# A change to a kernel

A Trainium2 kernel in raw Bass. Each change is traced through the code before it is run; then its result is given, and at the end why.

## The inputs

From the reference program:

~~~python
D_MODEL = 1024
BATCH = 1
SEQ = 512
DEPTH = 2
N_GROUPS = 4
GROUP_WIDTH = D_MODEL // N_GROUPS
D_MIX = N_GROUPS * GROUP_WIDTH
HEAD_DIM = 64
N_HEADS_G = GROUP_WIDTH // HEAD_DIM
RWKV_LORA = 32
RWKV_DECAY_SCALE = math.exp(-0.5)
RWKV_LNX_EPS = 64e-5
RWKV_IN = 3 * GROUP_WIDTH + 2 * RWKV_LORA
RWKV_COLS = RWKV_IN + GROUP_WIDTH
BRANCH_COLS = 4 * GROUP_WIDTH
W_IN_COLS = RWKV_COLS + 3 * BRANCH_COLS
CONV_WIDTH = 3
MOBA_BLOCK = 256
MOBA_TOPK = 3
MOBA_QBLOCK = 128
RET_CHUNK = 128
REL_BUCKETS = 32
REL_MAX_DIST = 128
NORM_EPS = 1e-6
kernel_name = "hymba_style_rwkv7_conv_moba_retnet_hybrid"
_drawn_inputs = setup_inputs
def setup_inputs(seed: int = 0) -> dict:
    key = jax.random.key(seed)
    ks = jax.random.split(key, 17)
    f32 = jnp.float32
    nrm = lambda k, shape: jax.random.normal(k, shape, f32)
    G, L = GROUP_WIDTH, RWKV_LORA
    return {
        "x": nrm(ks[0], (BATCH, SEQ, D_MODEL)),
        "norm_w": 1.0 + 0.02 * nrm(ks[1], (DEPTH, D_MODEL)),
        "w_in": nrm(ks[2], (DEPTH, D_MODEL, W_IN_COLS)) * D_MODEL ** -0.5,
        "w_out": nrm(ks[3], (DEPTH, D_MIX, D_MODEL)) * D_MIX ** -0.5,
        "rwkv_mu": jax.random.uniform(ks[4], (DEPTH, RWKV_IN), f32),
        "rwkv_w0": 0.5 * nrm(ks[5], (DEPTH, G)),
        "rwkv_w2": nrm(ks[6], (DEPTH, L, G)) * 0.5 * L ** -0.5,
        "rwkv_a0": 0.5 * nrm(ks[7], (DEPTH, G)),
        "rwkv_a2": nrm(ks[8], (DEPTH, L, G)) * 0.5 * L ** -0.5,
        "rwkv_k_k": 0.85 + 0.05 * nrm(ks[9], (DEPTH, G)),
        "rwkv_k_a": 1.0 + 0.05 * nrm(ks[10], (DEPTH, G)),
        "rwkv_r_k": 0.1 * nrm(ks[11], (DEPTH, N_HEADS_G, HEAD_DIM)),
        "rwkv_lnx_w": 1.0 + 0.02 * nrm(ks[12], (DEPTH, G)),
        "rwkv_lnx_b": 0.02 * nrm(ks[13], (DEPTH, G)),
        "conv_w": nrm(ks[14], (DEPTH, CONV_WIDTH, G)) * CONV_WIDTH ** -0.5,
        "rel_bias": 0.5 * nrm(ks[15], (REL_BUCKETS, N_HEADS_G)),
        "final_norm_w": 1.0 + 0.02 * nrm(ks[16], (D_MODEL,)),
    }
def setup_inputs(seed=0):
    import zlib
    import numpy as np
    out = dict(_drawn_inputs(seed))
    spreads = {}
    factors = {'rwkv_k_k': 8.0,
     'rwkv_lnx_w': 6.953,
     'rwkv_lnx_b': 6.882,
     'final_norm_w': 8.165,
     'rel_bias': 3.522}
    for name, (base, spread) in spreads.items():
        noise = np.random.default_rng([zlib.crc32(name.encode()), seed]).standard_normal(out[name].shape)
        drawn = base * np.exp(spread * noise) if base else spread * noise
        out[name] = __import__('jax').numpy.asarray(drawn.astype(out[name].dtype))
    for name, factor in factors.items():
        out[name] = (out[name] * factor).astype(out[name].dtype)
    return out
~~~

## The kernel

This version passes the check below. Parts that the changes do not touch are left out, as marked.

~~~python
import math
from contextlib import ExitStack
import numpy as np
import concourse.bass as bass
from concourse import mybir
F32 = mybir.dt.float32
F32R = mybir.dt.float32r
I32 = mybir.dt.int32
U8 = mybir.dt.uint8
ALU = mybir.AluOpType
ACT = mybir.ActivationFunctionType
AX_X = mybir.AxisListType.X
P = 128
DEPTH = 2
T = 512
D = 1024
G = 256
# ... lines 18 to 24 left out
LORA = 32
# ... lines 26 to 31 left out
RAW, HI, LO = 2, 4, 4
# ... lines 33 to 77 left out
    out, at = [], 0
# ... lines 79 to 81 left out
    return out
def unit_first(u):
    return sum(2 * len(PARTS[v % len(PARTS)]) for v in range(u))
# ... lines 85 to 94 stand in the diff
          ("block_rows", 2)]
    last = [("gate", "ret", 0), ("gate", "ret", 1)] + [("copy", j) for j in ("mq0", "mk0", "mq1", "mk1")] + [("gate", "moba", 0), ("gate", "moba", 1)]
    last += [("conv_c", 0), ("conv_c", 1), ("conv_h", 0), ("conv_h", 1), ("conv_b", 0), ("conv_b", 1), ("gate", "conv", 0), ("gate", "conv", 1)]
    slots = 2 * len(last)
    mid, after = [[] for _ in range(slots)], [[] for _ in range(slots)]
# ... lines 100 to 103 left out
    for i, step in [(INV0, ("inverse_x",)), (INV0, ("retain_past",)), (INV0, ("retain_out", 0)),
                    (INV0 + 1, ("inverse_y",)), (INV0 + 1, ("inverse_yt",)), (INV0 + 1, ("retain_out", 1)),
                    (INV0 + 2, ("corner_x",)), (INV0 + 3, ("corner_t",)), (9, ("ret_stat",)), (10, ("chunk_uw",)),
                    (11, ("chunk_gh",)), (17, ("chunk_y1",)), (21, ("ln_square",)), (22, ("ln_var",))]:
# ... lines 108 to 131 left out
        step, job = last[i // 2], project_name(last[i // 2])
# ... lines 133 to 152 left out
    layer = []
# ... lines 154 to 238 left out
def trunk_kernel(nc, x, norm_w, w_in, w_out, rwkv_mu, rwkv_w0, rwkv_w2, rwkv_a0, rwkv_a2, rwkv_k_k,
# ... lines 240 to 260 left out
    with ExitStack() as ctx:
        def sb(name, shape, dt=F32):
            return ctx.enter_context(nc.sbuf_tensor(name, shape, dt))
        bank = [ctx.enter_context(nc.psum_tensor(f"bank{i}", [P, 512], F32)) for i in range(8)]
        XY = sb("x_or_y", [P, KT, T])
        act_hi = sb("act_hi", [P, KT, T], F32R)
        act_lo = sb("act_lo", [P, KT, T], F32R)
        w_raw = sb("w_raw", [P, RAW, KT, P])
        w_hi = sb("w_hi", [P, HI, KT, P], F32R)
        w_lo = sb("w_lo", [P, LO, KT, P], F32R)
        PG = 1040
        pages = sb("pages", [P, 25 * PG])
        cst = sb("constants", [P, N_CONST])
        lmask = sb("level_mask", [P, CH], U8)
# ... lines 275 to 281 stand in the diff
        stat_hi = sb("stat_hi", [P, 2, T], F32R)
        stat_lo = sb("stat_lo", [P, 2, T], F32R)
        mean_r = sb("head_mean_r", [P, P], F32R)
        units = sb("units", [P, 3])
        def page(i, n=1):
            return pages[:, i * PG:(i + n - 1) * PG + 1024]
        def pair(i):
            return page(i).rearrange("p (a t) -> p a t", a=2)
# ... lines 290 to 295 left out
        one, norm_eps, lnx_eps = (units[:, i:i + 1] for i in range(3))
# ... lines 297 to 299 left out
        WA = page(10)[:, 0:T]
# ... lines 301 to 304 left out
        rows = {n: page(i).rearrange("p (t c) -> p t c", t=NT)
# ... lines 306 to 308 left out
        Ti, TiT = (page(i).rearrange("p (s j c) -> p s j c", s=2, j=2 * HEADS) for i in (3, 5))
# ... lines 310 to 316 left out
        norm_row = page(10)[0:1]
        first_pair = pages[:, 0:2 * D].rearrange("p (k r c) -> p k r c", k=KT, r=2)
        par_rows = page(24)[0:N_ROWS, 0:DEPTH * P].rearrange("r (l c) -> r l c", l=DEPTH)
        mask_words = page(11)[:, 0:CH].bitcast(I32)
        A_blk, T_blk, TT_blk, AT_prod = (page(6)[:, 256 * i:256 * (i + 1)].rearrange("p (i j) -> p i j", i=BLK) for i in range(4))
# ... lines 322 to 327 stand in the diff
        UW = pages[:, 21 * PG:21 * PG + 2048].rearrange("p (m x i) -> p m x i", m=MATS, x=2)
        GT, HP, ST = (page(i).rearrange("p (a c i) -> p a c i", a=2, c=NCH) for i in (5, 3, 6))
        RSB = pair(1)
        PB, PT = pair(1), pair(10)
        Y1 = pair(24)
        y_chunks = page(24).rearrange("p (n c i) -> p n c i", c=2, i=CH)
        CU = pages[:, 23 * PG:24 * PG].rearrange("p (a t) -> p a t", a=2)
        CA = pair(12)
        RST = page(24).rearrange("p (a c i) -> p a c i", a=2, c=NCH)
        LNS, RY, RSQ = pair(11), pair(8), pair(24)
        sem = {}
        def s(name):
            if name not in sem:
                sem[name] = ctx.enter_context(nc.semaphore(name))
            return sem[name]
        bank_full = [s(f"bank{i}_full") for i in range(8)]
        bank_read = [s(f"bank{i}_read") for i in range(8)]
# ... lines 345 to 351 stand in the diff
            "conv_pad": 1, "wa_scaled": 1, "wa_mixed": 1, "v_centred": 1, "kk_high": 2, "kk_split": 2, "rkv_high": 2, "rkv_split": 2,
            "ret_high": 2, "ret_split": 2, "ln_high": 2, "ln_split": 2, "eye_set": 1, "half_used": 2, "half_split": 2,
        }
        def at(name, layer, n=None):
            return s(name), layer * SIGNALS[name] + (SIGNALS[name] if n is None else n)
# ... lines 357 to 359 left out
        def read(job, layer, n=None):
# ... lines 361 to 366 left out
        def head_rows(hh):
            return slice(64 * hh, 64 * hh + 64)
# ... lines 369 to 396 left out
        def _(sp):
            def load(dst, src, name):
                sp.dma_start(dst, src).then_inc(s(name), 16)
# ... lines 400 to 402 left out
            def load_weights(i):
                layer, j = divmod(i, n_stream)
                if i >= 2 + RAW:
                    sp.wait_ge(s("w_split"), i - RAW + 1)
# ... lines 407 to 424 left out
            load(cst[:, 0:a1], consts[:, 0:a1], "const_a")
# ... lines 426 to 431 left out
            load(par_rows[0:6], rws(rwkv_mu[:, 0:768], 6), "par_loaded")
            load(par_rows[6:7, :, 0:64], rwkv_mu[:, 768:832].rearrange("l (r c) -> r l c", r=1), "par_loaded")
            for r0, a in ((W0, rwkv_w0), (A0, rwkv_a0), (KKP, rwkv_k_k), (KAP, rwkv_k_a), (LNW, rwkv_lnx_w), (LNB, rwkv_lnx_b)):
                load(par_rows[r0:r0 + 2], rws(a, 2), "par_loaded")
            load(par_rows[RKP:RKP + 2], rwkv_r_k.rearrange("l (r h) n -> r l (h n)", r=2), "par_loaded")
            load(par_rows[CONVW:CONVW + 6], conv_w.rearrange("l j (p c) -> (j p) l c", p=2), "par_loaded")
            for i in range(2, 2 + RAW):
                load_weights(i)
# ... lines 440 to 448 stand in the diff
                return bass.AP(scratch.tensor, (2 * first + c) * PITCH, [[CH, CH], [2 * PITCH, n], [1, CH]])
            def clear_inverses():
                sp.wait_ge(s("zeros"), 1)
                for scratch in (t_scratch, tt_scratch):
                    load(scratch.rearrange("m x -> (m x)").rearrange("(q y) -> q y", q=P), zeros, "cleared")
            def blocks_out(layer):
                sp.wait_ge(*read("scores31", layer))
                for c in range(2):
                    load(chunk_rows(a_scratch, c, 0, MATS), SC[head_rows(c), :, 128:192], "a_out")
                sp.wait_ge(s("a_out"), 32 * (layer + 1))
                load(A_blk, blocks_of(a_scratch), "blocks_in")
            def inverses_back(layer):
                sp.wait_ge(*at("blocks_done", layer))
                sp.wait_ge(s("cleared"), 32)
                load(blocks_of(t_scratch), T_blk, "t_out")
                sp.wait_ge(*at("blocks_turned", layer))
                load(blocks_of(tt_scratch), TT_blk, "tt_out")
# ... lines 466 to 481 left out
            for layer in range(DEPTH):
# ... lines 483 to 508 left out
                if layer < DEPTH - 1:
# ... lines 510 to 512 left out
                    for t in range(NT):
                        sp.wait_ge(*read(f"o1_{t}", layer))
                        load(x_scratch[t], x_rows[:, t, :], "x_spill")
            for t in range(NT):
                for a in range(2):
                    sp.wait_ge(*at(f"h_rows{a}", DEPTH, t + 1))
# ... lines 519 to 521 left out
        def _(pool):
            pool.memset(zeros[:, 0:P], 0.0).then_inc(s("zero_block"), 1)
            for to, value in ((one, 1.0), (norm_eps, NORM_EPS), (lnx_eps, LNX_EPS)):
# ... lines 525 to 528 left out
            pool.wait_ge(s("units"), 3)
            n_stream = len(STREAM)
            for i in range(DEPTH * n_stream):
# ... lines 532 to 537 stand in the diff
                    if i >= HI and (a == 0 or halves_alone):
                        pool.wait_ge(*free(i, a))
                    if (i, a) == (1, 0):
                        pool.wait_ge(s("w_high_first"), 1)
                    elif high_on_pool(i):
                        pool.wait_ge(*raw_in(i, a))
                        pool.tensor_tensor(w_hi[:, i % HI, k, 0:n], raw, one.unsqueeze(2).to_broadcast([P, H, n]), ALU.mult).then_inc(s("w_high_pool"), 1)
# ... lines 545 to 547 left out
                    low = w_hi[:, i % HI, k, n:2 * n] if lora else w_lo[:, i % LO, k, :]
                    ins = pool.tensor_tensor(low, raw, w_hi[:, i % HI, k, 0:n].bitcast(F32), ALU.subtract)
# ... lines 550 to 553 left out
                ins.then_inc(s("w_split"), 1)
        @block.tensor
        def _(pe):
            mm = pe.matmul
            def begin(job, layer):
                b, nf, nr, _ = locate(job, layer)
                if nr > 0:
                    pe.wait_ge(bank_read[b], nr)
                return bank[b]
            def end(ins, job, layer):
                ins.then_inc(bank_full[locate(job, layer)[0]], 1)
# ... lines 565 to 585 left out
            for layer in range(DEPTH):
                in_quarters = set()
                def product(job, n):
                    i = layer * len(STREAM) + STREAM.index(job)
                    if n == 0:
                        if job == "ret_g0":
                            pe.wait_ge(*at("half_split", layer, 2))
                        else:
                            pe.wait_ge(s("w_split"), i + 1)
                        begin(job, layer)
                    if n == 4 and job == "ret_g0":
                        pe.wait_ge(s("w_split"), i + 1)
# ... lines 598 to 623 left out
                def k_part(job, first, ns):
# ... lines 625 to 627 left out
                    for n in ns:
                        if first == 0 and n == 0:
                            if layer == 0:
                                pe.wait_ge(s("w_half"), i + 1)
                            else:
                                pe.wait_ge(s("w_split"), i + 1)
                            begin(job, layer)
                        if first == 0 and n == 4 and layer == 0:
                            pe.wait_ge(s("w_split"), i + 1)
# ... lines 637 to 663 left out
                def wide(part, t):
                    i = layer * len(STREAM) + STREAM.index(WIDE[0])
                    if t == 0:
                        pe.wait_ge(s("w_split"), i + 3 + part)
# ... lines 668 to 679 left out
                def shift(job):
                    if job not in ("k0", "k1"):
                        project(job)
                def copy(job):
# ... lines 684 to 692 left out
                def split_mean(job, p):
                    b = begin(job, layer)
                    mm(b[:, :], mean_r[:, :], stat_hi[:, p, :], start=True, stop=False)
# ... lines 696 to 712 stand in the diff
                        split_mean(f"bonus{p}", p)
                def to_rows(what):
                    src = {"v": V, "kap": PI, "bet": TA, "alp": AR[:, 0], "rk": RK}[what]
                    for p in range(2):
# ... lines 717 to 722 left out
                        b = begin(f"rows_{what}{p}", layer)
                        for t in range(NT):
                            ins = pe.transpose(b[:, t * P:(t + 1) * P], src[:, p, t * P:(t + 1) * P], ident)
                        end(ins, f"rows_{what}{p}", layer)
                def scores(t):
# ... lines 728 to 967 left out
                def out_rows(q, ts):
# ... lines 969 to 971 left out
                    pe.wait_ge(s("w_split"), i + 1)
# ... lines 973 to 1014 left out
        def _(act):
# ... lines 1016 to 1023 left out
            for two in (0, 2):
                for t in (two, two + 1):
                    act.wait_ge(s(f"x_loaded{t}"), 16)
                    go(page(12), page(17 + t), ACT.Square, scale=D ** -0.5, accum_out=mean_sq[:, t:t + 1]).then_inc(s("x_mean"), 1)
# ... lines 1028 to 1031 left out
                if two == 0:
                    act.wait_ge(*raw_in(1, 0))
                    go(w_hi[:, 1, 0:KT // 2, :], raw_of(1, slice(0, KT // 2), P), ACT.Copy).then_inc(s("w_high_first"), 1)
            for l in range(DEPTH):
                act.wait_ge(*full(f"params{l}", -1))
                go(par[:, l, :], ps(f"params{l}", -1)[:, 0:N_ROWS], ACT.Copy).then_inc(done(f"params{l}", -1), 1)
            def tile_high(i, halves=(0, 1)):
                n = 2 * LORA if STREAM[i % len(STREAM)] == "wa" else P
                for a in halves:
                    act.wait_ge(*free(i, a))
                    act.wait_ge(*raw_in(i, a))
                    k = slice(a * KT // 2, (a + 1) * KT // 2)
                    go(w_hi[:, i % HI, k, 0:n], w_raw[:, i % RAW, k, 0:n], ACT.Copy).then_inc(s("w_high"), 1)
            def weight_high(job, layer):
                i = layer * len(STREAM) + (STREAM.index(HIGH_BEHIND[job]) if job in HIGH_BEHIND else STREAM.index(job) + HI)
                if i < DEPTH * len(STREAM) and not high_on_pool(i):
                    tile_high(i)
            for layer in range(DEPTH):
                def shift(job):
                    act.wait_ge(*full(job, layer))
                    dst = {"k": K, "r": R, "v": V}[job[0]][:, int(job[1]), :] if job != "wa" else WA
# ... lines 1053 to 1055 left out
                        act.wait_ge(s("derived"), 5)
                    if job == "wa":
                        go(WLOW, ps(job, layer)[n:2 * n, :], ACT.Copy).then_inc(done(job, layer), 1)
# ... lines 1059 to 1064 stand in the diff
                def kk_input():
                    for p in range(2):
                        act.wait_ge(*read(f"k{p}", layer))
                        if layer > 0:
                            act.wait_ge(*full(f"var{p}", layer - 1))
                        go(stat_hi[:, p, :], K[:, p, :], ACT.Square, scale=par[:, layer, KKP + p:KKP + p + 1]).then_inc(s("kk_high"), 1)
                        go(KN[:, p, :], K[:, p, :], ACT.Square, scale=par[:, layer, KKP + p:KKP + p + 1]).then_inc(s("kk_sq"), 1)
                def kk_norm():
                    for p in range(2):
                        act.wait_ge(*full(f"kk{p}", layer))
# ... lines 1075 to 1084 stand in the diff
                        for z, dst, c in (("zw", TH, HW0), ("za", TA, HA0)):
                            act.wait_ge(*full(f"{z}{p}", layer))
                            go(dst[:, p, :], ps(f"{z}{p}", layer)[:, :], ACT.Tanh, scale=0.5, bias=der[:, layer, c + p:c + p + 1])\
                                .then_inc(done(f"{z}{p}", layer), 1)
                def decay_exp():
                    for p in range(2):
                        act.wait_ge(*at("decay_sum", layer, p + 1))
# ... lines 1092 to 1094 left out
                def factors(part):
                    for p in range(2) if part == 2 else ():
                        act.wait_ge(*full(f"kk{p}", layer))
                        act.wait_ge(*at("rkv", layer, p + 1))
                        go(stat_hi[:, p, :], R[:, p, :], ACT.Copy).then_inc(s("rkv_high"), 1)
                def gate(group, p):
# ... lines 1101 to 1105 left out
                    go(XY[:, k, :], ps(job, layer)[:, :], ACT.Tanh, scale=0.5).then_inc(done(job, layer), 1)
# ... lines 1107 to 1110 left out
                def wide_out(t):
# ... lines 1112 to 1115 left out
                    if t == 0:
                        for p in range(2):
                            act.wait_ge(*read(f"bonus{p}", layer))
# ... lines 1119 to 1124 left out
                def copy(job):
# ... lines 1126 to 1136 left out
                    go(dst, ps(job, layer)[:, :], ACT.Copy).then_inc(done(job, layer), 1)
                    if job == "rk1":
# ... lines 1139 to 1141 left out
                def to_rows(what):
                    for p in range(2):
# ... lines 1144 to 1146 left out
                        if what == "alp":
                            for t in range(NT):
                                ins = go(BA[:, t * HEADS + 2 * p:t * HEADS + 2 * p + 2, 1, :],
                                         src[:, t * P:(t + 1) * P].rearrange("p (h n) -> p h n", h=2), ACT.Copy)
                            ins.then_inc(done(job, layer), 1)
                        else:
                            go(rows[what][:, :, p * P:(p + 1) * P], src.rearrange("p (t c) -> p t c", t=NT), ACT.Copy).then_inc(done(job, layer), 1)
                def inverse_eye():
# ... lines 1155 to 1161 stand in the diff
                    return ps(job, layer)[:, :].rearrange("p (j c) -> p j c", j=2 * HEADS)
                def inverse_y():
                    for g in range(2):
                        act.wait_ge(*full(f"y{BLK}_{g}", layer))
                        go(Ti[:, g], by_j(f"y{BLK}_{g}"), ACT.Copy).then_inc(done(f"y{BLK}_{g}", layer), 1)
                def inverse_yt():
                    act.wait_ge(*full(f"yt{BLK}_0", layer))
                    go(TiT[:, 0], by_j(f"yt{BLK}_0"), ACT.Copy).then_inc(done(f"yt{BLK}_0", layer), 1)
                    act.wait_ge(*full(f"yt{BLK}_1", layer))
                    go(TiT[head_rows(0), 1], by_j(f"yt{BLK}_1")[head_rows(1)], ACT.Copy)
                    go(TiT[head_rows(1), 1], by_j(f"yt{BLK}_1")[head_rows(0)], ACT.Copy).then_inc(done(f"yt{BLK}_1", layer), 1)
                def corner_t():
                    for c in range(2):
                        act.wait_ge(*full(f"corner_t{c}", layer))
                        b = ps(f"corner_t{c}", layer)[:, 0:256].rearrange("p (j c) -> p j c", j=2 * HEADS)
                        for odd in range(2):
                            ins = go(TiT[quarter_rows(c ^ odd, 0), c, :, 32:64], b[quarter_rows(odd, 0)], ACT.Copy)
# ... lines 1179 to 1187 left out
                def attend_turn(u):
                    w = sum(w for _, _, w in unit_blocks(u))
                    for hh in range(2):
                        act.wait_ge(*full(f"pt{u}_{hh}", layer))
                        go(PT[:, hh, 0:w], ps(f"pt{u}_{hh}", layer)[:, 0:w], ACT.Copy).then_inc(done(f"pt{u}_{hh}", layer), 1)
                def conv_b(p):
                    weight_high(f"cb{p}", layer)
                def conv_h(p):
# ... lines 1196 to 1198 left out
                    go(CA[:, p, :], CU[:, p, 0:T], ACT.Copy, scale=par[:, layer, CONVW + p:CONVW + p + 1]).then_inc(s("conv_tap"), 1)
                def conv_c(p):
# ... lines 1201 to 1203 left out
                    go(CU[:, p, 2:T + 2], ps(f"cc{p}", layer)[:, :], ACT.Copy).then_inc(done(f"cc{p}", layer), 1)
                    weight_high(f"cc{p}", layer)
                def chunk_b():
                    blocks = BA.rearrange("p (g o h) x i -> p o g h x i", o=2, h=HEADS)
                    for odd in range(2):
                        act.wait_ge(*full(f"b{odd}", layer))
                        go(blocks[:, odd, :, :, 0, :], ps(f"b{odd}", layer)[:, :].rearrange("p (g h c) -> p g h c", g=2, h=HEADS), ACT.Copy)\
                            .then_inc(done(f"b{odd}", layer), 1)
                def chunk_uw():
                    for t in range(NT):
                        act.wait_ge(*full(f"uw{t}", layer))
                        go(UW[:, t * HEADS:(t + 1) * HEADS, :, :],
                           ps(f"uw{t}", layer)[:, :].rearrange("p (m x i) -> p m x i", m=HEADS, x=2), ACT.Copy)\
                            .then_inc(done(f"uw{t}", layer), 1)
                    weight_high("mq1", layer)
                def chunk_y():
                    act.wait_ge(*at("y_ret", layer))
                    for c in range(2):
                        act.wait_ge(*full(f"y{c}", layer))
                        rows_to, rows_from = (slice(0, P), slice(0, P)) if c == 0 else (head_rows(0), head_rows(1))
                        go(y_chunks[rows_to, :, c, :], ps(f"y{c}", layer)[rows_from, :].rearrange("p (n i) -> p n i", i=CH), ACT.Copy)\
# ... lines 1225 to 1231 stand in the diff
                        act.wait_ge(*full(f"ret_state{c}", layer))
                        go(states[:, :, 0:NT - c, c, :], ps(f"ret_state{c}", layer)[:, :].rearrange("p (a t i) -> p a t i", a=2, i=N)[:, :, 0:NT - c], ACT.Copy)\
                            .then_inc(done(f"ret_state{c}", layer), 1)
                def retain_out(c):
                    def chunks(v):
                        return v.rearrange("p a (t x i) -> p a t x i", x=2, i=CH)[:, :, :, c, :]
                    for i in range(2):
                        act.wait_ge(*full(f"ret_y{i}", layer))
                        act.wait_ge(*full(f"bonus{i}", layer))
                    y = ps(f"ret_y{c}", layer)[:, :].rearrange("p (a t i) -> p a t i", a=2, i=CH)
                    go(chunks(stat_hi), y, ACT.Square).then_inc(s("ret_high"), 1)
                    go(chunks(RSQ), y, ACT.Square).then_inc(s("ret_sq"), 1)
                    if c == 0:
                        ins = go(chunks(RY), y, ACT.Copy)
                    else:
                        go(chunks(RY)[head_rows(0)], y[head_rows(1)], ACT.Copy)
# ... lines 1248 to 1253 left out
                def ln_square():
                    for p in range(2):
# ... lines 1256 to 1258 left out
                        go(stat_hi[:, p, :], Y1[:, p, :], ACT.Square).then_inc(s("ln_high"), 1)
                        go(LNS[:, p, :], Y1[:, p, :], ACT.Square).then_inc(s("ln_sq"), 1)
                def ln_var():
                    for p in range(2):
                        act.wait_ge(*full(f"var{p}", layer))
                        go(LNS[:, p, :], ps(f"var{p}", layer)[:, :], ACT.Sqrt, bias=lnx_eps).then_inc(done(f"var{p}", layer), 1)
# ... lines 1265 to 1268 left out
                def split_y(k):
# ... lines 1270 to 1278 left out
                    go(act_hi[:, k, :], XY[:, k, :], ACT.Copy).then_inc(s("y_hi"), 1)
# ... lines 1280 to 1286 left out
                def row_norm(t):
# ... lines 1288 to 1294 left out
                    go(h_rows(t, 0), h_rows(t, 0), ACT.Copy, scale=rms[:, t:t + 1]).then_inc(s("h_rows0"), 1)
# ... lines 1296 to 1310 left out
                run = dict(wide=wide, wide_out=wide_out, shift=shift, kk_input=kk_input, kk_norm=kk_norm, lora_tanh=lora_tanh, lora=lora, factors=factors,
# ... lines 1312 to 1314 left out
                           ln_square=ln_square, ln_scale=ln_scale, ln_var=ln_var, ret_root=ret_root, split_y=split_y, out=out, out_end=out_end)
# ... lines 1316 to 1319 left out
        def _(dve):
            tt, ts, stt = dve.tensor_tensor, dve.tensor_scalar, dve.scalar_tensor_tensor
# ... lines 1322 to 1332 left out
            def low(t, layer, halves=(0, 1)):
# ... lines 1334 to 1339 left out
            for two in (0, 2):
                for t in (two, two + 1):
                    invert_root(t, 0)
                    for a in range(2):
                        if t == 0:
                            dve.wait_ge(*full(f"nw{a}", -1))
                        stt(h_rows(t, a), half(17 + t, a), rms[:, t:t + 1], ps(f"nw{a}", -1)[:, :], ALU.mult, ALU.mult).then_inc(s(f"h_rows{a}"), 1)
                for t, a in ((0, 0), (1, 0), (0, 1), (1, 1)) if two == 0 else ((2, 0), (2, 1), (3, 0), (3, 1)):
                    low(t, 0, (a,))
            runs = bucket_runs()
            def bias_runs(part):
                if part == 0:
                    dve.wait_ge(s("bias_in"), 16)
                for bucket, start, stop in runs[part * len(runs) // 4:(part + 1) * len(runs) // 4]:
                    ins = dve.tensor_copy(bias_rows[:, :, start:stop], bias_table[:, bucket, :].unsqueeze(2).to_broadcast([P, HEADS, stop - start]))
                if part == 3:
                    ins.then_inc(s("bias_rows"), 1)
            for l in range(DEPTH):
                dve.wait_ge(*read(f"params{l}", -1))
            for c, n, src, a, b in ((MUC, 7, MU, -1.0, 1.0), (HW0, 2, W0, 0.5, 0.0), (HA0, 2, A0, 0.5, 0.0),
# ... lines 1360 to 1366 stand in the diff
                def pads():
                    dve.memset(Pd[:, :, :, 0:1], 1.0).then_inc(s("pads"), 1)
                def shift(job):
                    dve.wait_ge(*read(job, layer, 1))
                    dst = {"k": K, "r": R, "v": V}[job[0]][:, int(job[1]), :] if job != "wa" else WA
# ... lines 1372 to 1374 left out
                    if job == "wa":
                        tt(WSUM, b[0:n, :], WLOW, ALU.add).then_inc(done(job, layer), 1)
                        dve.wait_ge(*at("wa_scaled", layer))
                        stt(dst[0:n, 1:T], WSUM[:, 0:T - 1], par[0:n, layer, c:c + 1], dst[0:n, 1:T], ALU.mult, ALU.add)\
# ... lines 1379 to 1382 left out
                    stt(dst[0:n, 1:T], b[0:n, 0:T - 1], par[0:n, layer, c:c + 1], dst[0:n, 1:T], ALU.mult, ALU.add)\
# ... lines 1384 to 1386 left out
                def stat_low(what, square):
                    for p in range(2):
                        n = 2 if what == "ret" else p + 1
                        dve.wait_ge(*at(f"{what}_high", layer, n))
                        dve.wait_ge(*at({"kk": "kk_sq", "rkv": "rkv", "ret": "ret_sq", "ln": "ln_sq"}[what], layer, n))
                        tt(stat_lo[:, p, :], square[:, p, :], stat_hi[:, p, :].bitcast(F32), ALU.subtract).then_inc(s(f"{what}_split"), 1)
                def kk_input():
                    stat_low("kk", KN)
                    if layer == 0:
                        bias_runs(2)
                def kk_unit(p):
                    dve.wait_ge(*read(f"kk{p}", layer))
# ... lines 1399 to 1404 stand in the diff
                    link(ts(TH, TH, 1.0, None, ALU.add))
                    for p in range(2):
                        dve.tensor_tensor_scan(TH[:, p, :], const("chunk_reset"), TH[:, p, :], 0.0, ALU.mult, ALU.add).then_inc(s("decay_sum"), 1)
                def factors(part):
                    flat = Pd.rearrange("p a c t -> p (a c) t")
                    chunks = lambda v: v.rearrange("p a (c t) -> p (a c) t", t=CH)
                    def placed(to, a, b, name):
                        to, a, b = (v.rearrange("p (b o x) t -> p b o x t", o=2, x=2) for v in (chunks(to), a, b))
                        tt(to[:, :, 0], a[:, :, 0], b[:, :, 0], ALU.mult).then_inc(s(name), 1)
                        for x in range(2):
                            tt(to[:, :, 1, 1 - x], a[:, :, 1, x], b[:, :, 1, x], ALU.mult).then_inc(s(name), 1)
                    if part == 0:
                        for p in range(2):
                            dve.wait_ge(*read(f"za{p}", layer))
                        for p in range(2):
                            c = mark(ts(KF[:, p, :], TA[:, p, :], der[:, layer, KA2 + p:KA2 + p + 1], der[:, layer, KA1 + p:KA1 + p + 1], ALU.mult, ALU.add))
                        dve.wait_ge(*at("kk_unit", layer))
# ... lines 1422 to 1424 left out
                    elif part == 1:
                        dve.wait_ge(*at("decay_exp", layer))
                        dve.wait_ge(s("dve_step"), n_step[0])
                        stt(TA, TA, -0.5, PI, ALU.mult, ALU.mult).then_inc(s("beta"), 1)
                        dve.wait_ge(*at("beta", layer))
                        tt(PI, K, PI, ALU.mult).then_inc(s("kappa"), 1)
# ... lines 1431 to 1434 left out
                    else:
# ... lines 1436 to 1438 left out
                        for p in range(2):
                            stt(R[:, p, :], R[:, p, :], par[:, layer, RKP + p:RKP + p + 1], K[:, p, :], ALU.mult, ALU.mult).then_inc(s("rkv"), 1)
                        stat_low("rkv", R)
                def bonus():
                    for p in range(2):
                        dve.wait_ge(*full(f"bonus{p}", layer))
                        stt(R[:, p, :], ps(f"bonus{p}", layer)[:, :], 64.0, V[:, p, :], ALU.mult, ALU.mult).then_inc(done(f"bonus{p}", layer), 1)
                def gate(group, p):
# ... lines 1447 to 1449 left out
                    stt(XY[:, k, :], XY[:, k, :], 1.0, ps(job, layer)[:, :], ALU.add, ALU.mult).then_inc(done(job, layer), 1)
                def scores(t):
                    for hh in range(2):
                        job = f"scores{t}{hh}"
                        dve.wait_ge(*full(job, layer))
                        tt(SC[:, slot(t, hh):slot(t, hh) + 3:2, :], ps(job, layer)[:, :].rearrange("p (a c) -> p a c", a=2),
                           const("score_mask").unsqueeze(1).to_broadcast([P, 2, 256]), ALU.mult).then_inc(done(job, layer), 1)
# ... lines 1457 to 1487 left out
                def rotate(job):
# ... lines 1489 to 1498 left out
                    tt(dst, dst, raw, ALU.add).then_inc(s("rotated"), 1)
# ... lines 1500 to 1513 left out
                def attend_norm(u):
                    e, n_q = unit_first(u), len(unit_blocks(u))
                    for hh in range(2):
# ... lines 1517 to 1519 left out
                        for j, (_, c0, w) in enumerate(unit_blocks(u)):
                            pb, n = PB[:, hh, c0:c0 + w], 2 * hh + j
                            ts(pb, pb, row_scale[:, n:n + 1], None, ALU.mult).then_inc(s("prob_norm"), 1)
# ... lines 1523 to 1531 left out
                def conv_h(p):
                    dve.wait_ge(*full(f"ch{p}", layer))
                    dve.wait_ge(*read(f"cc{p}", layer))
                    tt(CU[:, p, 2:T + 2], CU[:, p, 2:T + 2], ps(f"ch{p}", layer)[:, :], ALU.mult).then_inc(done(f"ch{p}", layer), 1)
# ... lines 1536 to 1540 left out
                def conv_b(p):
                    dve.wait_ge(*full(f"cb{p}", layer))
                    tt(CA[:, p, :], CA[:, p, :], ps(f"cb{p}", layer)[:, :], ALU.mult).then_inc(done(f"cb{p}", layer), 1)
# ... lines 1544 to 1589 left out
                def wide_out(t):
# ... lines 1591 to 1593 left out
                    tt(rows["rv"][:, t, :].rearrange("p (h n) -> p h n", h=HEADS), ps(f"wide{t}", layer)[:, c:c + G].rearrange("p (h n) -> p h n", h=HEADS),
                       decay[:, t, :].unsqueeze(2).to_broadcast([P, HEADS, N]), ALU.mult).then_inc(done(f"wide{t}", layer), 1)
# ... lines 1596 to 1610 left out
                def centre_v():
# ... lines 1612 to 1615 left out
                    stt(by_head, v_sum[:, :].unsqueeze(2).to_broadcast([P, MATS, N]), -1.0 / N, by_head, ALU.mult, ALU.add).then_inc(s("v_centred"), 1)
# ... lines 1617 to 1643 left out
                def ln_scale(p):
                    dve.wait_ge(s("dve_step"), n_step[0])
                    y = Y1[:, p, :]
                    tt(y, y, LNS[:, p, :], ALU.mult).then_inc(s("ln_scaled"), 1)
# ... lines 1648 to 1651 left out
                def split_y(k):
                    dve.wait_ge(*at("y_hi", layer, Y_ORDER.index(k) + 1))
                    tt(act_lo[:, k, :], XY[:, k, :], act_hi[:, k, :].bitcast(F32), ALU.subtract).then_inc(s("y_split"), 1)
                def add_out(a, t):
                    dve.wait_ge(*full(f"o{a}_{t}", layer))
                    dve.wait_ge(s(f"x_back{t}"), 16 * (layer + 1))
                    tt(XY[:, 2 * t + a, :], XY[:, 2 * t + a, :], ps(f"o{a}_{t}", layer)[:, :], ALU.add).then_inc(done(f"o{a}_{t}", layer), 1)
                def out(q):
# ... lines 1660 to 1664 left out
                    for t in ROW_ORDER:
                        dve.wait_ge(*read(f"o0_{t}", layer))
                        tt(h_rows(t, 0), XY[:, 2 * t, :], norm_next[:, 0:T], ALU.mult).then_inc(s("h_weighted"), 1)
                    dve.wait_ge(*at("sq_first", layer))
                    ts(sq_base, first_sq, NORM_EPS, None, ALU.add).then_inc(s("sq_base"), 1)
                def row_norm(t):
                    invert_root(t, layer + 1)
                    dve.wait_ge(*read(f"o1_{t}", layer))
                    stt(h_rows(t, 1), XY[:, 2 * t + 1, :], rms[:, t:t + 1], norm_next[:, T:2 * T], ALU.mult, ALU.mult).then_inc(s("h_rows1"), 1)
                def out_end():
                    turned = layer < DEPTH - 1
# ... lines 1676 to 1678 left out
                    if turned:
                        low(0, layer + 1)
                    row_norm(1)
                    add_out(1, 2)
                    if turned:
                        low(1, layer + 1)
                    row_norm(2)
                    add_out(1, 3)
                    row_norm(3)
                    if turned:
# ... lines 1689 to 1695 stand in the diff
                           wide_out=wide_out, retain_sum=retain_sum, retain_scores=retain_scores, centre_v=centre_v, ret_stat=ret_stat, ret_recip=ret_recip, ret_finish=ret_finish,
                           ln_recip=ln_recip, ln_scale=ln_scale, rwkv_finish=rwkv_finish, split_y=split_y,
                           out=out, out_end=out_end, decay_exp=pads)
# ... lines 1699 to 1754 left out
~~~

## The check

Each version is built for the chip and then run in the instruction-level simulator with its race detector on. The run must end, and the outputs must be finite and agree with the reference within bounds. A version can fail by a data race, a semaphore race, a deadlock, NaN or inf, wrong values, a read of memory that it has not written, or a refusal by the build. The simulator fills memory that was never written with NaN and refuses most reads of bytes that still belong to an earlier tile.

## Change 1, to the kernel above

~~~diff
--- before.py
+++ after.py
@@ -85,10 +85,10 @@
 def layer_steps():
     s = [("k_pair",)]
     s += [("shift", "k0"), ("shift", "k1"), ("kk_input",), ("shift", "wa"), ("shift", "r0"), ("kk_square",),
-          ("kk_norm",), ("kk_unit", 0), ("lora_tanh",), ("shift", "r1"), ("kk_unit", 1), ("lora",), ("shift", "v0"), ("decay_scan",), ("shift", "v1"),
+          ("kk_norm",), ("kk_unit", 0), ("lora_tanh",), ("shift", "r1"), ("lora_low",), ("kk_unit", 1), ("shift", "v0"), ("lora",), ("decay_scan",), ("shift", "v1"),
           ("decay_exp",), ("factors", 0), ("gate", "rwkv", 0), ("factors", 1), ("gate", "rwkv", 1), ("factors", 2)]
-    s += [("copy", "rq0"), ("copy", "rq1"), ("bonus",), ("rotate", "rq0"),
-          ("copy", "rk0"), ("rotate", "rq1"), ("scores", 0), ("scores", 1), ("copy", "rk1"), ("rotate", "rk0"), ("to_rows", "v"), ("scores", 2),
+    s += [("copy", "rq0"), ("copy", "rq1"), ("rotate", "rq0"),
+          ("copy", "rk0"), ("rotate", "rq1"), ("bonus",), ("scores", 0), ("scores", 1), ("copy", "rk1"), ("rotate", "rk0"), ("to_rows", "v"), ("scores", 2),
           ("scores", 3), ("wide", 0, 0), ("wide", 0, 1), ("rotate", "rk1"), ("wide", 0, 2), ("wide", 0, 3),
           ("to_rows", "kap"), ("to_rows", "bet"), ("block_rows", 0), ("wide", 1, 0), ("wide", 1, 1), ("wide_out", 0), ("wide_out", 1),
           ("to_rows", "alp"), ("block_rows", 1), ("wide", 1, 2), ("wide", 1, 3), ("wide_out", 2), ("centre_v",), ("wide_out", 3), ("to_rows", "rk"),
@@ -275,7 +275,7 @@
         bias = sb("bias", [P, HEADS, T])
         par = sb("params", [P, DEPTH, N_ROWS])
         der = sb("params_derived", [P, DEPTH, N_DER])
-        lora_w = sb("lora_w", [4 * LORA, DEPTH, P])
+        lora_w = sb("lora_w", [3 * LORA, 2, DEPTH, G], F32R)
         small = sb("small", [P, 36])
         w_end = sb("chunk_decay", [P, 2, NCH])
         v_sum = sb("v_sum", [P, MATS])
@@ -322,6 +322,7 @@
         zeros = pages[:, 9 * PG:10 * PG]
         eps_page = page(10)
         norm_next = page(2)
+        lora_raw = page(2)[0:3 * LORA].rearrange("p (z l c) -> p z l c", z=2, l=DEPTH)
         row_sum, row_scale, row_max = small[:, 0:4], small[:, 4:8], small[:, 20:24]
         mean_sq, root, rms = small[:, 8:12], small[:, 12:16], small[:, 16:20]
         first_sq, sq_base = small[:, 28:32], small[:, 32:36]
@@ -345,7 +346,7 @@
         SIGNALS = {
             "root": NT, "rms": NT, "h_rows0": NT, "h_rows1": NT, "h_hi": 2 * NT, "out_used": len(OUT_EARLY),
             "sq_first": NT, "sq_base": 1, "sq_last": NT, "h_weighted": NT,
-            "kk_sq": 2, "kk_unit": 2, "lora_in": 2, "lora_copied": 1, "decay_sum": 2,
+            "kk_sq": 2, "kk_unit": 2, "lora_in": 2, "lora_high": 4, "lora_bent": 1, "decay_sum": 2,
             "decay_exp": 4, "beta": 1, "kappa": 1, "alpha": 3, "rho": 3, "rkv": 2, "pads": 1, "blocks_done": 1, "blocks_turned": 1, "ret_prefix": 1, "ret_inner": 1, "conv_tap": 2, "ln_scaled": 2, "ln_affine": 2,
             "rotated": 4, "logit_max": 16, "prob": 16, "prob_norm": 16, "first_state": 1, "ln_sq": 2,
             "ret_sq": 2, "ret_root": 2, "y_hi": KT, "y_split": KT, "y_conv": 2, "y_ret": 2, "y_rwkv": 2,
@@ -440,9 +441,9 @@
             load(bias_table, rel_bias.partition_broadcast(P), "bias_in")
             load(cst[:, a1:], consts[:, a1:], "const_b")
             load(mask_words, level_masks, "const_b")
-            for p in range(2):
-                for r, w in ((2 * p, rwkv_w2), (2 * p + 1, rwkv_a2)):
-                    load(lora_w[r * LORA:(r + 1) * LORA], w[:, :, p * P:(p + 1) * P].rearrange("l k c -> k l c"), "const_b")
+            for r in range(3):
+                for z, w in enumerate((rwkv_w2, rwkv_a2)):
+                    load(lora_raw[r * LORA:(r + 1) * LORA, z], w.rearrange("l k c -> k l c"), "lora_loaded")
             def blocks_of(scratch):
                 return bass.AP(scratch.tensor, 0, [[BLK * CH + BLK, P], [CH, BLK], [1, BLK]])
             def chunk_rows(scratch, c, first, n):
@@ -532,6 +533,17 @@
                 halves_alone = STREAM[i % n_stream] in (WIDE[-1], "ret_g0")
                 lora = STREAM[i % n_stream] == "wa"
                 n = 2 * LORA if lora else P
+                if i == 6:
+                    pool.wait_ge(s("lora_loaded"), 16 * 6)
+                    for z in range(2):
+                        pool.tensor_tensor(lora_w[:, z], lora_raw[:, z], one[0:3 * LORA].unsqueeze(2).to_broadcast([3 * LORA, DEPTH, G]), ALU.mult).then_inc(s("lora_weight"), 1)
+                if i == 7:
+                    pool.wait_ge(s("lora_weight"), 2)
+                    pool.wait_ge(s("w_split"), i)
+                    low = slice(LORA, 2 * LORA)
+                    for z in range(2):
+                        pool.tensor_tensor(lora_w[low, z], lora_raw[low, z], lora_w[low, z].bitcast(F32), ALU.subtract).then_inc(s("lora_weight"), 1)
+                    pool.wait_ge(s("lora_weight"), 4)
                 for a in range(2):
                     k = slice(a * H, (a + 1) * H)
                     raw = raw_of(i, k, n)
@@ -696,17 +708,19 @@
                     end(mm(b[:, :], mean_r[:, :], stat_lo[:, p, :], start=False, stop=True), job, layer)
                 def kk_square():
                     if layer == 0:
-                        pe.wait_ge(s("const_b"), 16 * 6)
+                        pe.wait_ge(s("const_b"), 16 * 2)
                         pe.wait_ge(s("mean_r"), 1)
                     for p in range(2):
                         pe.wait_ge(*at("kk_split", layer, p + 1))
                         split_mean(f"kk{p}", p)
                 def lora():
-                    pe.wait_ge(*at("lora_in", layer))
-                    for p in range(2):
-                        for z, r0 in (("zw", 2 * p * LORA), ("za", (2 * p + 1) * LORA)):
-                            b = begin(f"{z}{p}", layer)
-                            end(mm(b[:, :], lora_w[r0:r0 + LORA, layer, :], WA[r0:r0 + LORA, :], start=True, stop=True, tile_position=(r0, 0)), f"{z}{p}", layer)
+                    if layer == 0:
+                        pe.wait_ge(s("lora_weight"), 4)
+                    for p in range(2):
+                        for z, name in enumerate(("zw", "za")):
+                            pe.wait_ge(*at("lora_in", layer, 2 - z))
+                            b = begin(f"{name}{p}", layer)
+                            end(mm(b[:, :], lora_w[:, z, layer, p * P:(p + 1) * P], stat_hi[0:3 * LORA, z, :], start=True, stop=True), f"{name}{p}", layer)
                 def bonus():
                     for p in range(2):
                         pe.wait_ge(*at("rkv_split", layer, p + 1))
@@ -1059,6 +1073,8 @@
                         act.wait_ge(*read(job, layer))
                         go(dst[0:n], WSUM, ACT.Identity, scale=der[0:n, layer, c:c + 1]).then_inc(s("wa_scaled"), 1)
                     else:
+                        if job == "v0" and layer == 0:
+                            act.wait_ge(s("lora_weight"), 4)
                         go(dst[0:n], ps(job, layer)[0:n, :], ACT.Identity, scale=der[0:n, layer, c:c + 1]).then_inc(done(job, layer), 1)
                     if job != "r0":
                         weight_high(job, layer)
@@ -1075,10 +1091,12 @@
                         go(KN[:, p, :], ps(f"kk{p}", layer)[:, :], ACT.Sqrt, scale=64.0).then_inc(done(f"kk{p}", layer), 1)
                 def lora_tanh():
                     act.wait_ge(*at("wa_mixed", layer))
-                    go(WA[2 * LORA:4 * LORA], WA[0:2 * LORA], ACT.Copy).then_inc(s("lora_copied"), 1)
-                    act.wait_ge(*at("lora_copied", layer))
-                    for r0 in (0, 2 * LORA):
-                        go(WA[r0:r0 + LORA], WA[r0:r0 + LORA], ACT.Tanh).then_inc(s("lora_in"), 1)
+                    go(WA[0:LORA], WA[0:LORA], ACT.Tanh).then_inc(s("lora_bent"), 1)
+                    for z in (1, 0):
+                        if z == 0:
+                            act.wait_ge(*at("lora_bent", layer))
+                        for r in range(2):
+                            go(stat_hi[r * LORA:(r + 1) * LORA, z, :], WA[z * LORA:(z + 1) * LORA], ACT.Copy).then_inc(s("lora_high"), 1)
                     weight_high("r0", layer)
                 def lora():
                     for p in range(2):
@@ -1155,7 +1173,7 @@
                     if layer > 0:
                         act.wait_ge(s("x_spill"), 16 * NT * layer)
                     else:
-                        act.wait_ge(s("const_b"), 16 * 6)
+                        act.wait_ge(s("const_b"), 16 * 2)
                     go(Xe.rearrange("p s j c -> p (s j) c"), const("eye64").unsqueeze(1).to_broadcast([P, 4 * HEADS, CH]), ACT.Copy)\
                         .then_inc(s("eye_set"), 1)
                 def by_j(job):
@@ -1225,7 +1243,7 @@
                             .then_inc(done(f"y{c}", layer), 1)
                 def retain_state():
                     if layer == 0:
-                        act.wait_ge(s("const_b"), 16 * 6)
+                        act.wait_ge(s("const_b"), 16 * 2)
                     act.wait_ge(*at("rotated", layer))
                     states = RST.rearrange("p a (t x) i -> p a t x i", x=2)
                     for c in range(2):
@@ -1360,7 +1378,7 @@
                                     (KA2, 2, KAP, 0.5, 0.0), (KA1, 2, KAP, -0.5, 1.0)):
                 ts(der[:, :, c:c + n], par[:, :, src:src + n], a, b, ALU.mult, ALU.add).then_inc(s("derived"), 1)
             dve.wait_ge(s("derived"), 5)
-            dve.wait_ge(s("const_b"), 16 * 6)
+            dve.wait_ge(s("const_b"), 16 * 2)
             link(dve.tensor_copy(lmask[:, :], mask_words))
             dve.tensor_copy(mean_r[:, :], head_mean).then_inc(s("mean_r"), 1)
             for layer in range(DEPTH):
@@ -1399,6 +1417,11 @@
                     link(ts(KN[:, p, :], KN[:, p, :], 1e-12, None, ALU.max))
                     link(dve.reciprocal(KN[:, p, :], KN[:, p, :]))
                     stt(KN[:, p, :], K[:, p, :], par[:, layer, KKP + p:KKP + p + 1], KN[:, p, :], ALU.mult, ALU.mult).then_inc(s("kk_unit"), 1)
+                def lora_low():
+                    for z in (1, 0):
+                        dve.wait_ge(*at("lora_high", layer, 4 - 2 * z))
+                        r = slice(z * LORA, (z + 1) * LORA)
+                        tt(stat_hi[2 * LORA:3 * LORA, z, :], WA[r], stat_hi[r, z, :].bitcast(F32), ALU.subtract).then_inc(s("lora_in"), 1)
                 def decay_scan():
                     for p in range(2):
                         dve.wait_ge(*read(f"zw{p}", layer))
@@ -1689,7 +1712,7 @@
                         low(2, layer + 1)
                         low(3, layer + 1)
                 run = dict(shift=shift, kk_input=kk_input, ret_low=lambda: stat_low("ret", RSQ),
-                           ln_square=lambda: stat_low("ln", LNS), kk_unit=kk_unit, decay_scan=decay_scan, factors=factors, bonus=bonus,
+                           ln_square=lambda: stat_low("ln", LNS), kk_unit=kk_unit, lora_low=lora_low, decay_scan=decay_scan, factors=factors, bonus=bonus,
                            gate=gate, scores=scores, block_rows=block_rows, inverse_x=inverse_x, corner_x=corner_x, rotate=rotate,
                            attend_scores=attend_scores, attend_norm=attend_norm, attend_out=attend_out, conv_c=conv_c, conv_h=conv_h, conv_taps=conv_taps, conv_b=conv_b,
                            conv_out=conv_out, chunk_gh=chunk_gh, chunk_h=chunk_h, queries=queries, chain=chain, chunk_y=chunk_y,
~~~

### Trace

1. The hunks, in order:
   - `layer_steps`: `lora_low` added after `r1`, `lora` moved behind `v0`, `bonus` moved behind `("rotate", "rq1")`.
   - `lora_w`: [128, 2, 128] F32 becomes [96, 2, 2, 256] F32R.
   - `lora_raw`: a new view of `page(2)`.
   - `SIGNALS`: `lora_high` 4, `lora_bent` 1; `lora_copied` goes.
   - SP: six loads on `lora_loaded`. Four `const_b` loads go.
   - Pool: rounding at i=6, residual at i=7, on `lora_weight`.
   - PE: K=96 products from `stat_hi`.
   - ACT: wait before `v0`; `lora_tanh` fills `stat_hi`.
   - ACT, DVE and PE: `const_b` waits drop from 96 to 32.
   - DVE: `lora_low`, and its entry in `run`.

2. Space. `lora_w` grows from 1024 to 4096 bytes per partition, by 3072. `N_CONST` is left out, so the total cannot be formed. The visible large tensors are `pages` 104000, `XY` and the two `act` tensors 49152, `w_raw` 8192, `w_hi` and `w_lo` 32768, `bias` 8192, `stat_*` 8192 and `mean_r` 512, together 211008. With `lora_w` this is 215104, against 224 KiB = 229376 active. The Trainium skill (SBUF) puts about 208 KiB as usable after descriptor scratch, yet the old visible sum plus the constants already exceeds it. The reservation in this build cannot be read off, so a small residual risk stays.

3. `const_b` count. The remaining loads are `cst[:, a1:]` and `mask_words`: 2 x 16 = 32. Each printed waiter (PE `kk_square`, ACT `inverse_eye`, `retain_state`, DVE setup) now uses `16 * 2`. No printed waiter remains at 96. `lora_loaded` gets 3 x 2 = 6 loads, 96, and Pool waits `16 * 6`: all of them, so no partial count is used.

4. Shapes. `page(2)[0:96]` has 1024 columns = 2 x 2 x 256. A load's destination is [32, 2, 256] and its source `l k c -> k l c` is [32, 2, 256]. On Pool, `one[0:96].unsqueeze(2)` is [96,1,1], broadcast to [96,2,256], which matches `lora_w[:, z]`. All operands are SBUF, legal for Pool.

5. Who else owns page 2 early? `first_pair` covers columns 0 to 2047, while page 2 begins at 2080. The x pages are 17 and up, `norm_row` and `eps_page` are page 10, the masks page 11. The next occupant appears to be V: the added `if job == "v0" and layer == 0: act.wait_ge(s("lora_weight"), 4)` guards it. V's page line is left out. `norm_next` is loaded in left-out lines. Printed lines show no earlier writer.

6. Pool residual. At i=7, `lora_weight` >= 2 orders both rounding writes ahead. `low` is rows 32..63: raw minus rounded, in place with the same pattern. The final count is 4. Rows 0..31 and 64..95 keep the rounded weight. Can the wait on `w_split` >= 7 stick? Pool itself has incremented once for each of i=0..6, giving 7. It closes.

7. Does ACT's wait for `lora_weight` 4 close a cycle? Pool must finish i=6. That needs raw tile 6, which SP loads after `w_split` >= 6-2+1 = 5; the high part of tile 6; and the slot freed by product 2. By `STREAM.index(job) + HI` tile 6's high part sits behind stream item 2, apparently `wa`, whose ACT shift is ahead of `v0`. `weight_high("r1")` asks for tile 8, whose raw load needs `w_split` >= 7, reached when i=6 ends and before the i=7 block needs anything from ACT. Nothing in Pool's path awaits `v0`. `STREAM` itself is left out, but the printed path has no cycle.

8. ACT `lora_tanh`. Tanh writes WA rows 0..31 and raises `lora_bent`. For z=1, rows 32..63 are copied to `stat_hi` rows 0..31 and 32..63, giving `lora_high` 1, 2. For z=0 the wait on `lora_bent` precedes two copies, 3, 4. Rows read by z=1 are disjoint from the tanh's. The separate wait matters, as the skill treats same-engine read after write as needing a semaphore.

9. May ACT overwrite `stat_hi` yet? PE read it for `kk0` and `kk1`. `kk_norm` precedes `lora_tanh` on ACT and waits `full(kk0)` and `full(kk1)`. DVE's `stat_low("kk")` reads came before those products through `kk_split`. Closed, in layer 1 too, as the counts are per layer.

10. DVE `lora_low`. z=1 waits `lora_high` 2 and reads WA[32:64] with `stat_hi[32:64, 1]`; z=0 waits 4 and reads WA[0:32] with `stat_hi[0:32, 0]`. The two SBUF inputs share a quadrant each time, so the hang of two inputs in different quadrants (the Trainium skill, VectorE) does not arise. Output rows are 64..95. `lora_in` rises to 1, then 2. In layer 1 the waits are 4+2=6 and 4+4=8. All right.

11. PE `lora`. `zw` waits `lora_in` 2, `za` waits 1: right, since z=1 comes first. The sum over 96 rows is Wh·Ah + Wl·Ah + Wh·Al, the expected three-term split. Rows 0..31, 32..63 and 64..95 are each written before use: weights by `lora_weight` 4, activations by `lora_in`, which follows `lora_high`. The output is 512 fp32, one bank. Both operands are F32R and start at partition 0, so dropping `tile_position` fits.

12. Next writer of `stat_hi`: ACT `factors(2)`. ACT's `lora` waited `full` of zw0, za0, zw1, za1, so PE's reads ended. It rewrites all 128 rows. WA on page 10: its last readers are ACT and DVE, both before `lora_in`, and any later owner ordered behind the z products is ordered behind them.

13. Reordered steps. On PE `v0` now comes before `lora`. ACT and DVE drain `v0` independently of the z jobs, and DVE `decay_scan` comes after its `v0` shift. `bonus` later: `stat_hi` and `stat_lo` keep R's parts until `ret_high`, which waits `full(bonus)`; `wide_out` waits `read(bonus)`. Could `rk0`'s copy or a rotation land on R or V? The destinations are in left-out lines. The bank table is apparently derived from the step list; its code is left out too.

14. Forecast: no printed line leads to a failure. The riskiest new access is the `lora_raw` staging in page 2, closed by `lora_weight` >= 4 ahead of the `v0` write; next is `stat_hi` reuse, closed by `full(kk)` and `full(z)`. What remains is unseen space, page overlap and the moved `bonus`. The version is expected to pass.

Verdict before the run: it passes the check (chance of passing: 75 in 100).

### Result

The version passed the check. It also gave the right result on a Trainium2 chip.

## Why change 1 passed

A near version failed with a data race:

~~~text
RaceCondition: Serialization hazard (Pool instruction with Q7 core 2 reading SBUF partitions 32-47 then Pool instruction with Q7 core 0 reading SBUF partitions 32-47): the earlier instruction is Pool instruction #34 and engine Pool is only synchronized with Pool instructions through #32 when the current instruction issues; two Q7 cores both reading, or both writing, the same 16 SBUF partitions at the same time can corrupt data and hang the Pool engine (seen on trn2 hardware). Make the Pool engine wait for the earlier instruction's completion before it issues the current one.
Earlier instruction:
[cut]
~~~

From that version to this one:

~~~diff
--- before.py
+++ after.py
@@ -540,7 +540,9 @@
                 if i == 7:
                     pool.wait_ge(s("lora_weight"), 2)
+                    pool.wait_ge(s("w_split"), i)
                     low = slice(LORA, 2 * LORA)
                     for z in range(2):
                         pool.tensor_tensor(lora_w[low, z], lora_raw[low, z], lora_w[low, z].bitcast(F32), ALU.subtract).then_inc(s("lora_weight"), 1)
+                    pool.wait_ge(s("lora_weight"), 4)
                 for a in range(2):
                     k = slice(a * H, (a + 1) * H)
~~~

The place most exposed is Pool at `i == 7`. Its residual reads start at partition 32 (`low = slice(LORA, 2 * LORA)`), so core 0 works on partitions 32-47. Operands that start at 0, such as the weight-tile operands before and after, give 32-47 to core 2.

The Trainium skill (GPSIMD) adds that consecutive Pool instructions are no barrier between cores.

In the near version only `pool.wait_ge(s("lora_weight"), 2)` stood before the residual. It covers the two rounding instructions at `i == 6`, but not tile 6's own split, issued after them. The message fits: core 2 came first, then core 0, with Pool instruction #34 outside a synchronization that reached #32. Instruction #34 is likely part of tile 6's split; the printed part does not name its line.

`pool.wait_ge(s("w_split"), i)` asks for 7, which the last split of tile 6 raises, and so covers that work. `pool.wait_ge(s("lora_weight"), 4)` closes the opposite change, from start 32 back to start 0 at tile 7. A version lacking only that second wait was not run.

The trace in hindsight. The forecast was right, but the deciding hazard was not examined. Step 6 recounted `w_split` to 7 only to ask whether the wait could stick, and treated `lora_weight` 4 as a final count; neither was tied to the change of start partition. Step 14 named page 2 staging and `stat_hi` reuse as the riskiest accesses instead. The result settles that the build found space (step 2) and that the checker accepts the moved `bonus` (step 13). Steps 5, 7 and 13 leaned on left-out page, `STREAM` and bank-table lines.

To carry over. When a change adds a Pool instruction whose operands start at another partition than its neighbours' do, map each 16-partition group to its core in both, and check for a completion wait before and after it that covers the most recent neighbours.
